# A change to a kernel

A Trainium2 kernel in raw Bass. Each change is traced through the code before it is run; then its result is given, and at the end why.

## The inputs

From the reference program:

~~~python
D_MODEL = 1024
BATCH = 1
SEQ = 256
DEPTH = 2
D_MIX = D_MODEL
POOL_WIDTH = D_MIX // 4
POOL_WINDOWS = (2, 4, 8, 16)
POOL_GROUP = POOL_WIDTH // len(POOL_WINDOWS)
QK_NOPE = 128
QK_ROPE = 64
V_HEAD = 128
ATTN_WIDTH = D_MIX - POOL_WIDTH
N_HEADS = ATTN_WIDTH // V_HEAD
Q_LORA = 384
KV_LORA = 256
IN_WIDTH = POOL_WIDTH + Q_LORA + KV_LORA + QK_ROPE
ROPE_THETA = 10000.0
Q_BLOCK = 128
N_EXPERTS = 64
TOP_K = 8
N_GROUPS = 8
TOPK_GROUPS = 4
D_EXPERT = D_MODEL // 4
ROUTED_SCALE = 2.5
DISPATCH_BLOCK = 256
DEEPNORM_ALPHA = (2.0 * DEPTH) ** 0.25
DEEPNORM_BETA = (8.0 * DEPTH) ** -0.25
LN_EPS = 1e-5
RMS_EPS = 1e-6
kernel_name = "hybrid_pool_mla_moe_deepnorm_adaln"
_drawn_inputs = setup_inputs
def setup_inputs(seed: int = 0) -> dict:
    key = jax.random.key(seed)
    ks = jax.random.split(key, 26)
    L, D, E, F = DEPTH, D_MODEL, N_EXPERTS, D_EXPERT
    def nrm(k, shape, scale):
        return jax.random.normal(k, shape, jnp.float32) * scale
    return {
        "x": nrm(ks[0], (BATCH, SEQ, D), 1.0),
        "c": nrm(ks[1], (BATCH, D), 1.0),
        "positions": (jnp.arange(SEQ, dtype=jnp.int32)[None, :]
                      + jax.random.randint(ks[2], (BATCH, 1), 0, 4096, dtype=jnp.int32)),
        "w_ada": nrm(ks[3], (L, D, 6 * D), D ** -0.5),
        "b_ada": nrm(ks[4], (L, 6 * D), 0.01),
        "w_in": nrm(ks[5], (L, D, IN_WIDTH), D ** -0.5),
        "q_norm_g": 1.0 + nrm(ks[6], (L, Q_LORA), 0.01),
        "kv_norm_g": 1.0 + nrm(ks[7], (L, KV_LORA), 0.01),
        "w_uq": nrm(ks[8], (L, Q_LORA, N_HEADS * (QK_NOPE + QK_ROPE)), Q_LORA ** -0.5),
        "w_ukv": nrm(ks[9], (L, KV_LORA, N_HEADS * (QK_NOPE + V_HEAD)), KV_LORA ** -0.5),
        "w_pool": nrm(ks[10], (L, len(POOL_WINDOWS), POOL_GROUP, POOL_GROUP), POOL_GROUP ** -0.5),
        "pool_scale": 1.0 + nrm(ks[11], (L, POOL_WIDTH), 0.1),
        "w_out": nrm(ks[12], (L, D_MIX, D), DEEPNORM_BETA * D_MIX ** -0.5),
        "ln1_g": 1.0 + nrm(ks[13], (L, D), 0.01),
        "ln1_b": nrm(ks[14], (L, D), 0.01),
        "w_router": nrm(ks[15], (L, D, E), D ** -0.5),
        "router_bias": nrm(ks[16], (L, E), 0.01),
        "w_exp_gate": nrm(ks[17], (L, E, D, F), D ** -0.5),
        "w_exp_up": nrm(ks[18], (L, E, D, F), D ** -0.5),
        "w_exp_down": nrm(ks[19], (L, E, F, D), DEEPNORM_BETA * F ** -0.5),
        "w_sh_gate": nrm(ks[20], (L, D, F), D ** -0.5),
        "w_sh_up": nrm(ks[21], (L, D, F), D ** -0.5),
        "w_sh_down": nrm(ks[22], (L, F, D), DEEPNORM_BETA * F ** -0.5),
        "ln2_g": 1.0 + nrm(ks[23], (L, D), 0.01),
        "ln2_b": nrm(ks[24], (L, D), 0.01),
    }
def setup_inputs(seed=0):
    import zlib
    import numpy as np
    out = dict(_drawn_inputs(seed))
    spreads = {}
    factors = {'q_norm_g': 7.072, 'kv_norm_g': 4.11}
    for name, (base, spread) in spreads.items():
        noise = np.random.default_rng([zlib.crc32(name.encode()), seed]).standard_normal(out[name].shape)
        drawn = base * np.exp(spread * noise) if base else spread * noise
        out[name] = __import__('jax').numpy.asarray(drawn.astype(out[name].dtype))
    for name, factor in factors.items():
        out[name] = (out[name] * factor).astype(out[name].dtype)
    return out
~~~

## The kernel

This version passes the check below. Parts that the changes do not touch are left out, as marked.

~~~python
from contextlib import ExitStack
import numpy as np
import concourse.bass as bass
from concourse import mybir
P = 128
F32 = mybir.dt.float32
F32R = mybir.dt.float32r
I32 = mybir.dt.int32
ALU = mybir.AluOpType
ACT = mybir.ActivationFunctionType
AX_X = mybir.AxisListType.X
NT = 2
T = NT * P
D = 1024
KT = D // P
L = 2
assert L == 2
WINDOWS = (2, 4, 8, 16)
POOL = 256
QL, KVL, ROPE, NOPE, VH = 384, 256, 64, 128, 128
HALF = ROPE // 2
H = 6
INW = POOL + QL + KVL + ROPE
HW = INW // 2
QW = NOPE + ROPE
E, NG, TOPG, TOPK = 64, 8, 4, 8
F = 256
FT = F // P
PAIR_UNIT = P // 2
QUAD_UNIT = P // 4
RING = 4
SLOTS = 6
HEAD = 2
FORCED = (4, 2)
CYCLES = 10
CYCLE = 6
NROUNDS = HEAD + 2 * CYCLES
assert 2 * HEAD + CYCLES * CYCLE == E
PAIR_RANKS = ((0, 2, 16, 4, 14, 6, 8, 10, 18, 12, 20, 22), (0, 18, 16, 4, 10, 6, 8, 14, 2, 12, 20, 22))
QUAD_RANKS = ((44, 56, 60, 40, 32, 52, 48, 24, 28, 36), (28, 56, 60, 40, 32, 52, 48, 44, 24, 36))
ALPHA = (2.0 * L) ** 0.25
LN_EPS, RMS_EPS = 1e-5, 1e-6
ROUTED = 2.5
SCALE = float(QW) ** -0.5
NEG = -1e30
ADA_W = 2048
ADA_BUFS = 4
ADA_JOBS = ((None, 0, 8), (None, 24, 32))
NEXT_JOB = 16
CHUNKS = 4
CHUNK_W = 2 * D // CHUNKS
P0_W = KT * CHUNK_W
WIN_ORDER = (5, 6, 7, 0, 1, 2, 3, 4)
TWO_PI_PARTS = (6.28125, 0.0019350051879882812, 3.0199159819567396e-07)
MAGIC = 12582912.0
SLOT_W = 3 * KT * F
W2_W = 3456
B0 = 1
MAXB = B0 + L * ((HEAD + CYCLES) * (T // PAIR_UNIT) + CYCLES * (T // QUAD_UNIT))
C_ID = 0
C_MASK = C_ID + P
C_UP = C_MASK + 3 * P
C_ONE = C_UP + P
C_IOTA = C_ONE + P
C_FREQ = C_IOTA + PAIR_UNIT
C_LT = C_FREQ + HALF
C_KEY = C_LT + NG * NG
C_KEYC = C_KEY + L * E
C_NUM = C_KEYC + L
C_ORDER = C_NUM + 1
C_WEIGHT = C_ORDER + L * E
C_STEP = C_WEIGHT + E
C_SEL = C_STEP + T // QUAD_UNIT
C_SEL4 = C_SEL + 1
C_N = C_SEL4 + 4
# ... lines 76 to 86 left out
        order = [r + g for r in PAIR_RANKS[l][:HEAD] for g in range(2)]
        weight = [1.0] * (2 * HEAD)
        for quad, pair in zip(QUAD_RANKS[l], PAIR_RANKS[l][HEAD:]):
# ... lines 90 to 116 left out
def decoder_trunk(nc, x, c, positions, w_ada, b_ada, w_in, q_norm_g, kv_norm_g, w_uq, w_ukv, w_pool,
                  pool_scale, w_out, ln1_g, ln1_b, w_router, router_bias, w_exp_gate, w_exp_up,
                  w_exp_down, w_sh_gate, w_sh_up, w_sh_down, ln2_g, ln2_b, consts_dram, band_dram, out):
    mod_dram = nc.dram_tensor("mod_rows", (L, 6 * D), F32, kind="Internal").ap()
    ds = bass.ds
    with ExitStack() as ctx:
        ctx.enter_context(nc.allow_non_contiguous_dma(reason="short vectors laid on partitions"))
        def sb(name, cols, dt=F32, rows=P):
            return ctx.enter_context(nc.sbuf_tensor(name, [rows, cols], dt))
        def sem(name):
            return ctx.enter_context(nc.semaphore(name))
        ring = sb("ring", RING * SLOT_W)
        w1_at = -(-nc.sbuf_base // 32) * 32
        w1 = sb("w1", 2 * NT * D + SLOT_W)
# ... lines 131 to 134 left out
        scat = ctx.enter_context(nc.sbuf_tensor("scat", [P, T + 2 * D + NT * P], F32R))
        probs = nc.alloc_sbuf_tensor_at("probs", [P, H * 3 * P], F32, offset=scat_at)
        idg = ctx.enter_context(nc.sbuf_tensor("idg", [P, 8 + P + 8], F32R))
# ... lines 138 to 160 left out
        ukv3 = ring[:, ADA_BUFS * ADA_W:ADA_BUFS * ADA_W + 2 * H * 256].rearrange("p (k n) -> p k n", k=2)
        router3 = router_sb[:, :].rearrange("p (k e) -> p k e", k=KT)
        ident = const[:, C_ID:C_ID + P]
        mask = const[:, C_MASK:C_MASK + 3 * P]
        upper = const[:, C_UP:C_UP + P]
        steady = const[:, C_MASK:C_MASK + 4 * P]
        ones = const[:, C_ONE:C_ONE + P]
        freq = const[:, C_FREQ:C_FREQ + HALF]
        one_of_32 = const[:, C_SEL:C_SEL + 1]
        one_of_4 = const[:, C_SEL4:C_SEL4 + 4]
        g2_col, b2_col = colk[:, 0:KT], colk[:, KT:2 * KT]
        slot_at = [(ring, k * SLOT_W) for k in range(RING)] + [(flex, 0), (w1, 2 * NT * D)]
        UP_AT = [KT * F] * 4 + [2 * KT * F, KT * F]
        DOWN_AT = [2 * KT * F] * 4 + [KT * F, 2 * KT * F]
        def part_w(s, first, n):
            tensor, base = slot_at[s]
            return tensor[:, base + first:base + first + n]
        def gate_w(s):
            return part_w(s, 0, KT * F).rearrange("p (k f) -> p k f", k=KT)
        def up_w(s):
            return part_w(s, UP_AT[s], KT * F).rearrange("p (k f) -> p k f", k=KT)
        def down_w(s):
            return part_w(s, DOWN_AT[s], KT * F).rearrange("p (k d) -> p k d", k=FT)
        c32v = c32[:, :].rearrange("p (k n) -> p k n", k=KT)
        ada_at = [ring[:, i * ADA_W:(i + 1) * ADA_W] for i in range(3)] + [w1[:, 4 * ADA_W:5 * ADA_W]]
        ada = [a.rearrange("p (g n) -> p g n", g=4) for a in ada_at]
        def p0_chunk(c):
            base = c * P0_W if c < 3 else 2 * SLOT_W + NT * INW
            return ring[:, base:base + P0_W].rearrange("p (k h n) -> p k h n", k=KT, h=2)
# ... lines 190 to 192 left out
        def carve(n):
            at[0] += n
            return ring[:, at[0] - n:at[0]]
# ... lines 196 to 214 left out
        PT = temp[:, 768:1536].rearrange("p (b n) -> p b n", b=2)
        junk = temp[:, 1536:1536 + QL]
        mt = [0]
        def moe(n):
            mt[0] += n
            return w2[:, mt[0] - n:mt[0]]
        hTb = moe(KT * P).rearrange("p (k n) -> p k n", k=KT)
        ST = scat[:, 0:T]
        y_hi, y_lo = scat[:, T:T + D], scat[:, T + D:T + 2 * D]
        S = scat[:, T + 2 * D:].rearrange("p (j n) -> p j n", j=NT)
# ... lines 225 to 229 left out
        R = moe(NT * E).rearrange("p (j e) -> p j e", j=NT)
# ... lines 231 to 233 left out
        TW = 8 + P
# ... lines 235 to 242 left out
        def rt(i, n=NT * E):
            return mod_rows[:, i:i + n]
# ... lines 245 to 251 left out
        G = rt(256).rearrange("p (j e) -> p j e", j=NT)
# ... lines 253 to 292 left out
        ps = ctx.enter_context(nc.psum_tensor("ps", [P, 8, 512], F32))
        acc1 = rows[:, 0:ADA_W]
        acc3 = ps[:, 0:4, :].rearrange("p (j h) n -> p j h n", j=NT)
        MOD_BANK = (None, 6, 7)
        LAT_BANK = (4, 5, 7)
        X2_BANK = ((4, 5), (5, 7))
        JOB_BANK = (2, 3, 4, 5, 7)
        B_F, B_T, B_0, B_1 = 4, 5, 6, 7
        P0_COL = 448
        GATE_BANK, GATE_COL = (1, 3), (NT * E, 0)
# ... lines 303 to 319 left out
        gu_landed = [[sem(f"gu_landed{half}_{i}") for i in range(SLOTS // 2)] for half in range(2)]
        down_landed = [sem(f"down_landed{i}") for i in range(SLOTS // 2)]
        def passed(eng):
            eng.sem_inc(s["waits_passed"], 1)
        def btab_value(eng, r):
            return eng.value_load(btab[0:1, ds(r, 1)], min_val=B0, max_val=MAXB)
        def blocks(eng, r):
            begin = btab_value(eng, r)
            return begin, btab_value(eng, r + 1)
        def placed(eng, place):
            return eng.value_load(otab[0:1, ds(place, 1)], min_val=0, max_val=E - 1)
        block = ctx.enter_context(nc.Block())
        def start_counts(eng, counts="", twice="", ones=()):
            for n in counts.split():
                eng.sem_inc(s[n], B0)
            for n in twice.split():
                eng.sem_inc(s[n], 2 * B0)
            for one in ones:
                eng.sem_inc(one, 1)
        @block.sync
        def _(sp):
            sp.dma_start(c8, c.rearrange("b (k p) -> (b k) p", p=P)).then_inc(s["c_in"], 16)
            for i, src in enumerate((ln2_g, ln2_b)):
                sp.dma_start(gb16[i * KT:(i + 1) * KT, :], src[0:1, :].rearrange("a (k p) -> (a k) p", p=P)).then_inc(s["c_in"], 16)
            sp.dma_start(const[:, :], consts_dram).then_inc(s["consts_in"], 16)
            sp.dma_start(posi, positions.rearrange("b (j p) -> p (b j)", p=P)).then_inc(s["pos_in"], 16)
            sp.dma_start(x3, x.rearrange("b (j p) d -> p (b j) d", p=P)).then_inc(s["x_in"], 16)
            def ada_tiles(l, part, kts):
                for kt in kts:
                    n = ADA_JOBS[l][part] + kt
                    sp.wait_ge(ada_used[n % ADA_BUFS], n // ADA_BUFS + 1)
                    src = w_ada[ds(l, 1), kt * P:(kt + 1) * P, part * ADA_W:(part + 1) * ADA_W]
                    sp.dma_start(ada[n % ADA_BUFS], src.rearrange("a p (g n) -> p (a g) n", g=4)).then_inc(ada_landed[n % ADA_BUFS], 16)
            def next_tiles(kts):
                for kt in kts:
                    n = NEXT_JOB + kt
                    sp.wait_ge(ada_used[n % ADA_BUFS], n // ADA_BUFS + 1)
                    src = w_ada[1:2, kt * P:(kt + 1) * P, 0:ADA_W]
                    sp.dma_start(ada_at[n % ADA_BUFS], src.rearrange("a p n -> p (a n)")).then_inc(ada_landed[n % ADA_BUFS], 16)
            def ada_bias(l, part):
                sp.wait_ge(s["bias_zeroed"], l + 1)
                src = b_ada[ds(l, 1), part * ADA_W:(part + 1) * ADA_W]
                sp.dma_start(mod_bias[part][0:P:32, :], src.rearrange("a (g n) -> (a g) n", g=4)).then_inc(s["bias_in"], 16)
            def store_mod(l, part):
                sp.wait_ge(s["mod_val_ready"], l * 2 + part)
                dst = mod_dram[ds(l, 1), part * ADA_W:(part + 1) * ADA_W].rearrange("a (g n) -> (a g) n", g=4)
                sp.dma_start(dst, mod_val[part][0:P:32, :]).then_inc(s["mod_written"], 16)
            def lay(w, l):
                return w[ds(l, 1)]
            def load_gate_up(l, half, slots, experts):
                dst, w = ((gate_w, w_exp_gate), (up_w, w_exp_up))[half]
                for slot, e in zip(slots, experts):
                    src = w[ds(l, 1), ds(e, 1)].rearrange("a b (p k) f -> p (a b k) f", k=KT)
                    sp.dma_start(dst(slot), src).then_inc(gu_landed[half][slot // 2], 16)
            def load_down(l, slots, experts):
                for slot, e in zip(slots, experts):
                    sp.dma_start(down_w(slot), w_exp_down[ds(l, 1), ds(e, 1)].rearrange("a b (p k) d -> p (a b k) d", k=FT)).then_inc(down_landed[slot // 2], 16)
            def row(dst, src, sm_):
                sp.dma_start(dst, src.to_broadcast([P, D])).then_inc(sm_, 16)
            def load_w_in(l, first, end, piece):
                src = lay(w_in, l).rearrange("a (k p) n -> p (a k) n", p=P)
                sp.dma_start(win3[:, first:end, :], src[:, first:end, :]).then_inc(win_landed[piece], 16)
            def vectors(l):
                sp.dma_start(colv[:, 0:3], lay(q_norm_g, l).rearrange("a (k p) -> p (a k)", p=P)).then_inc(s["vec_in"], 16)
                sp.dma_start(colv[:, 3:5], lay(kv_norm_g, l).rearrange("a (k p) -> p (a k)", p=P)).then_inc(s["vec_in"], 16)
                sp.dma_start(colv[:, 5:7], lay(pool_scale, l).rearrange("a (k p) -> p (a k)", p=P)).then_inc(s["vec_in"], 16)
            def load_pool(l):
                for g in range(2):
                    sp.dma_start(wpool3[:, g, :], w_pool[ds(l, 1), 2 * g:2 * g + 2].rearrange("a g c d -> (a g c) d")).then_inc(s["wpool_in"], 16)
            def load_uq(l):
                sp.dma_start(uq3, lay(w_uq, l).rearrange("a (k p) n -> p (a k) n", p=P)).then_inc(s["uq_in"], 16)
            def load_ukv(l):
                sp.dma_start(ukv3, lay(w_ukv, l).rearrange("a (k p) n -> p (a k) n", p=P)).then_inc(s["ukv_in"], 16)
            sp.wait_ge(s["acc0_zeroed"], 1)
# ... lines 394 to 397 left out
            for l in range(L):
                def mod_row(dst, m, sm_):
                    row(dst, mod_dram[ds(l, 1), m * D:(m + 1) * D], sm_)
                if l == 0:
                    for ck in range(CHUNKS):
                        for half in range(2):
                            kts = slice(half * KT // 2, (half + 1) * KT // 2)
                            for h in range(2):
                                first = h * D + ck * CHUNK_W // 2
                                src = w_ada[0:1, :, first:first + CHUNK_W // 2].rearrange("a (k p) n -> p (a k) n", p=P)
                                sp.dma_start(p0_chunk(ck)[:, kts, h, :], src[:, kts, :]).then_inc(p0_landed[2 * ck + half], 16)
                        load_w_in(0, 2 * ck, 2 * ck + 2, ck)
                    sp.dma_start(band_sb, band_dram).then_inc(s["band_in"], 16)
                    vectors(0)
                    load_uq(0)
                    load_pool(0)
                    sp.wait_ge(s["p0_done"], 3)
                    load_ukv(0)
                    ada_tiles(0, 1, (0, 1, 2, 3))
                    ada_bias(0, 1)
                    ada_bias(0, 2)
                else:
                    quads, used = btab_value(sp, NROUNDS - 1), btab_value(sp, NROUNDS)
                    sp.wait_ge(s["down_done"], quads * 2)
                    passed(sp)
                    load_w_in(1, 5, 8, 3)
                    ada_tiles(1, 1, (0, 1, 2, 3))
                    load_ukv(1)
                    sp.wait_ge(s["gath_done"], (used + 1) * 2)
                    passed(sp)
                    load_w_in(1, 0, 3, 0)
                    load_w_in(1, 3, 5, 1)
                    sp.wait_ge(s["layer_ready"], 1)
                    ada_bias(1, 1)
                    ada_bias(1, 2)
                    vectors(1)
                    sp.dma_start(band_sb, band_dram).then_inc(s["band_in"], 16)
                    load_uq(1)
                    load_pool(1)
                    ada_tiles(1, 1, (4, 5, 6, 7))
                    ada_tiles(1, 2, (0, 1, 2, 3))
                sp.wait_ge(s["proj_done"], (l + 1) * NT)
                def load_w_out(first, end):
                    src = lay(w_out, l).rearrange("a (k p) n -> p (a k) n", p=P)
                    sp.dma_start(wout3[:, first:end, :], src[:, first:end, :]).then_inc(s["wout_in"], 16)
                if l == 0:
                    ada_tiles(0, 1, (4, 5))
                load_w_out(0, 4)
                load_w_out(4, 8)
# ... lines 447 to 455 left out
                for dst, src in ((g1_col, lay(ln1_g, l)), (b1_col, lay(ln1_b, l))):
                    sp.dma_start(dst, src.rearrange("a (p k) -> p (a k)", k=KT)).then_inc(s["cols_in"], 16)
                sp.wait_ge(s["jobs_done"], (l + 1) * 12)
                sp.dma_start(rbias, lay(router_bias, l).to_broadcast([P, E])).then_inc(s["rbias_in"], 16)
# ... lines 460 to 474 left out
                if l:
                    row(lng_row, lay(ln1_g, l), s["rows1_in"])
                    row(lnb_row, lay(ln1_b, l), s["rows1_in"])
                for dst, m in ((sc2_col, 4), (sh2_col, 3)):
                    sp.dma_start(dst, mod_dram[ds(l, 1), m * D:(m + 1) * D].rearrange("a (p k) -> p (a k)", k=KT)).then_inc(s["cols_in"], 16)
                if l == 0:
                    next_tiles((5, 6, 7))
                sp.wait_ge(s["pv_ready"], (l + 1) * H)
                sp.dma_start(gate_w(3), lay(w_sh_gate, l).rearrange("a (p k) f -> p (a k) f", k=KT)).then_inc(s["sh_landed"], 16)
                sp.dma_start(up_w(3), lay(w_sh_up, l).rearrange("a (p k) f -> p (a k) f", k=KT)).then_inc(s["sh_landed"], 16)
                sp.dma_start(down_w(3), lay(w_sh_down, l).rearrange("a (k p) d -> p (a k) d", p=P)).then_inc(s["sh_landed"], 16)
                if l == 0:
                    for n in range(NEXT_JOB + 4, NEXT_JOB + 7):
                        sp.wait_ge(ada_used[n % ADA_BUFS], n // ADA_BUFS + 2)
                else:
                    for n in range(ADA_JOBS[1][2] + 4, ADA_JOBS[1][2] + 7):
                        sp.wait_ge(ada_used[n % ADA_BUFS], n // ADA_BUFS + 2)
                for half in range(2):
                    load_gate_up(l, half, (0,), (0,))
                load_down(l, (0,), (0,))
                load_down(l, (1,), (1,))
                if l == 0:
                    for half in range(2):
                        load_gate_up(l, half, (2,), (2,))
                    load_down(l, (2,), (2,))
                sp.wait_ge(s["x1_ready"], (l + 1) * NT)
                mod_row(g_row, 5, s["rows2_in"])
                row(lng_row, lay(ln2_g, l), s["rows2_in"])
                row(lnb_row, lay(ln2_b, l), s["rows2_in"])
                sp.wait_ge(s["otab_ready"], l + 1)
                passed(sp)
                if l == 0:
                    later = [placed(sp, 2 * HEAD + g) for g in range(2)]
                    for half in range(2):
                        load_gate_up(l, half, (5,), later[1:])
                    sp.wait_ge(s["sh_up_done"], l + 1)
                    passed(sp)
                    for slot, e in ((3, 3), (4, later[0])):
                        for half in range(2):
                            load_gate_up(l, half, (slot,), (e,))
                    load_down(l, (5,), later[1:])
                    sp.wait_ge(s["sh_free"], l + 2)
                    passed(sp)
                    load_down(l, (3,), (3,))
                    sp.wait_ge(s["gates_split"], 2 * l + 2)
                    passed(sp)
                    load_down(l, (4,), later[:1])
                else:
                    experts = [placed(sp, FORCED[l] + g) for g in range(2)]
                    for half in range(2):
                        load_gate_up(l, half, (2,), experts[:1])
                    sp.wait_ge(s["sh_up_done"], l + 1)
                    passed(sp)
                    for half in range(2):
                        load_gate_up(l, half, (3,), experts[1:])
                    load_down(l, (2,), experts[:1])
                    sp.wait_ge(s["sh_free"], l + 2)
                    passed(sp)
                    load_down(l, (3,), experts[1:])
                    sp.wait_ge(s["gates_split"], 2 * l + 2)
                    passed(sp)
                    experts = [placed(sp, 2 * HEAD + g) for g in range(2)]
                    for half in range(2):
                        load_gate_up(l, half, (4, 5), experts)
                    load_down(l, (4, 5), experts)
                sp.wait_ge(s["table_ready"], l + 2)
                passed(sp)
                def refill(l, q, used_round, place):
                    used = btab_value(sp, used_round + 1)
                    experts = [placed(sp, place + g) for g in range(2)]
                    slots = (2 * q, 2 * q + 1)
                    sp.wait_ge(s["gate_done"], used)
                    passed(sp)
                    load_gate_up(l, 0, slots, experts)
                    sp.wait_ge(s["gu_done"], used)
                    passed(sp)
                    load_gate_up(l, 1, slots, experts)
                    sp.wait_ge(s["down_done"], used * 2)
                    passed(sp)
                    load_down(l, slots, experts)
                refill(l, 0, 0, 2 * HEAD + 2)
                refill(l, 1, 1, 2 * HEAD + 4)
                with sp.Fori(1, CYCLES) as i:
                    refill(l, 2, i * 2 + HEAD - 2, i * CYCLE + 2 * HEAD)
                    refill(l, 0, i * 2 + HEAD - 2, i * CYCLE + 2 * HEAD + 2)
                    refill(l, 1, i * 2 + HEAD - 1, i * CYCLE + 2 * HEAD + 4)
            for j in range(NT):
# ... lines 562 to 567 left out
        def _(pe):
# ... lines 569 to 577 left out
            def keep_busy(bank, n, width=512):
                for _ in range(n):
                    mm(ps[:, bank, 0:width], ident, steady[:, 0:width], start=True, stop=True)
            def modulation(l, part, kts):
                for kt in kts:
                    n = ADA_JOBS[l][part] + kt
                    pe.wait_ge(ada_landed[n % ADA_BUFS], (n // ADA_BUFS + 1) * 16)
                    passed(pe)
                    for g in range(4):
                        last = mm(ps[32 * g:32 * g + 32, MOD_BANK[part], :], c32v[:, kt, :], ada[n % ADA_BUFS][:, g, :],
                                  start=kt == 0, stop=kt == KT - 1)
                    last.then_inc(ada_used[n % ADA_BUFS], 1)
            def column_sums(acc, part):
                for g in range(4):
                    last = mm(ps[32 * g:32 * g + 32, MOD_BANK[part], :], ones[:, 0:32], acc[:, g * 512:(g + 1) * 512],
                              start=True, stop=True)
                return last
            def project_in(kt, j, first, end):
                for half in range(2):
                    last = mm(ps[:, 2 * j + half, 0:HW], xT3[:, kt, j * P:(j + 1) * P],
                              win3[:, kt, half * HW:(half + 1) * HW], start=first, stop=end)
                if end:
                    last.then_inc(s["proj_done"], 1)
            loads = [0] * (SLOTS // 2)
            for l in range(L):
                if l == 0:
                    def turn_x(c):
                        if c >= 2:
                            pe.wait_ge(s["xT_ready"], 2 * (c - 1))
                        for kt in (2 * c, 2 * c + 1):
                            for j in range(NT):
                                last = tr(ps[:, 4 + c % 2, (kt % 2) * T + j * P:(kt % 2) * T + (j + 1) * P],
                                          x3[:, j, kt * P:(kt + 1) * P], ident)
                        last.then_inc(s["xT_done"], 1)
# ... lines 612 to 615 left out
                    def turn_chunk(c):
                        pe.wait_ge(s["p0_done"], c + 1)
                        for i in range(2):
                            for h in range(2):
                                at_col = c * CHUNK_W + h * CHUNK_W // 2 + i * P
                                last = mm(ps[:, 7, h * KT + 2 * c + i:h * KT + 2 * c + i + 1], acc0[:, at_col:at_col + P],
                                          ones[:, 0:1], start=True, stop=True)
                        last.then_inc(s["p0_columns"], 1)
# ... lines 624 to 637 left out
                    def turn_x2(j):
                        pe.wait_ge(s["n2_ready"], j + 1)
                        if j:
                            pe.wait_ge(s["xT_ready"], 2 * KT)
                        tv = t3[:, j, :].rearrange("p (k q) -> p k q", k=KT)
                        for upper_half in (1, 0):
                            for k in range(4):
                                last = tr(ps[:, X2_BANK[j][upper_half], k * P:(k + 1) * P], tv[:, 4 * upper_half + k, :], ident)
                            last.then_inc(s["xT_done"], 1)
# ... lines 647 to 687 left out
                def job_bank(n):
                    if n in (5, 6):
                        pe.wait_ge(s["jobsD_ready"], l * 2 + n - 4)
                    elif n >= 7:
                        pe.wait_ge(s["jobsA_ready"], l * 10 + n - 6)
                    return ps[:, JOB_BANK[n % 5], :]
# ... lines 694 to 744 left out
                def turn_probs(h):
                    pe.wait_ge(s["probs_ready"], l * H + h + 1)
                    for i in range(3):
                        last = tr(ps[:, h, i * P:(i + 1) * P], sP[:, h, i * P:(i + 1) * P], ident)
                    last.then_inc(s["pT_done"], 1)
# ... lines 750 to 774 left out
                def mix(j, half):
                    for kt in range(KT):
                        last = mm(acc3[:, j, half, :], xT3[:, kt, j * P:(j + 1) * P],
                                  wout3[:, kt, half * 512:(half + 1) * 512], start=kt == 0, stop=kt == KT - 1)
                    last.then_inc(s["mix_done"], 1)
                def turn_normed(j):
                    pe.wait_ge(s["t_ready"], l * NT + j + 1)
                    tv = t3[:, j, :].rearrange("p (q k) -> p k q", k=KT)
                    for kt in range(KT):
                        tr(ps[:, 4 + kt // 2, (kt % 2) * T + j * P:(kt % 2) * T + (j + 1) * P],
                           tv[:, kt, :], ident).then_inc(s["h2T_done"], 1)
# ... lines 786 to 796 left out
                def shared(w, bank, f, kts=range(KT)):
                    for kt in kts:
                        last = mm(ps[:, bank, f * T:(f + 1) * T], w[:, kt, f * P:(f + 1) * P], xT3[:, kt, :],
                                  start=kt == 0, stop=kt == KT - 1)
                    return last
                def logits(j, kt):
                    return mm(ps[:, 1, j * E:(j + 1) * E], xT3[:, kt, j * P:(j + 1) * P], router3[:, kt, :],
                              start=kt == 0, stop=kt == KT - 1)
                def shared_gate(j, f):
                    at_col = GATE_COL[j] + f * P
                    for kt in range(KT):
                        last = mm(ps[:, GATE_BANK[j], at_col:at_col + P], gate_w(3)[:, kt, f * P:(f + 1) * P],
                                  xT3[:, kt, j * P:(j + 1) * P], start=kt == 0, stop=kt == KT - 1)
                    return last
# ... lines 811 to 849 left out
                mm(ps[0:1, 0, 5 * E:6 * E], const[0:E, C_NUM:C_NUM + 1], place[0:E, :], start=True, stop=True).then_inc(s["order_done"], 1)
                shared(up_w(3), 2, 1, range(4, KT)).then_inc(s["sh_up_done"], 1)
                def gather(half):
                    q = slice(half * 512, (half + 1) * 512)
                    for j in range(NT):
                        for part in (hx_hi, hx_lo):
                            last = mm(ps[:, B_0 + half, :], S[:, j, :], part[:, j, q],
                                      start=j == 0 and part is hx_hi, stop=j == NT - 1 and part is hx_lo)
                    last.then_inc(s["gath_done"], 1)
                def turn_gathered(b, half):
                    pe.wait_ge(s["G_ready"], (b + l) * 2 + half + 1)
                    passed(pe)
                    for k in range(4):
                        c = 4 * half + k
                        last = tr(ps[:, B_1 - half, k * P:(k + 1) * P], G_sb[:, c * P:(c + 1) * P], ident)
                    last.then_inc(s["gT_done"], 1)
                def turned(b):
                    for j in range(NT):
                        last = mm(ps[:, B_T, j * TW:(j + 1) * TW], S[:, j, :], turn_by[j], start=True, stop=True)
                    last.then_inc(s["ST_done"], 1)
# ... lines 870 to 877 left out
                for j in reversed(range(NT)):
                    if j == 0:
# ... lines 880 to 888 left out
                        passed(pe)
                    for f in range(FT):
                        for half in range(2):
                            last = mm(acc3[:, j, half, :], shmid[:, f, j * P:(j + 1) * P],
                                      down_w(3)[:, f, half * 512:(half + 1) * 512], start=f == 0, stop=f == FT - 1)
                last.then_inc(s["sh_free"], 1)
                pe.wait_ge(s["table_ready"], l + 2)
                passed(pe)
                end = btab_value(pe, 0)
                for rd in range(NROUNDS):
                    if rd < HEAD:
                        pairs = (rd,)
                    else:
                        pairs = (2, 0) if (rd - HEAD) % 2 == 0 else (1,)
                    slots = [2 * q + g for q in pairs for g in range(2)]
                    for q in pairs:
                        loads[q] += 1
                    begin, end = end, btab_value(pe, rd + 1)
                    unit = P // len(slots)
                    for q in pairs:
                        pe.wait_ge(gu_landed[0][q], loads[q] * 32)
                    passed(pe)
                    with pe.Fori(begin, end) as b:
                        pe.wait_ge(s["hT_ready"], (b + l + 1) * 2)
                        pe.wait_ge(s["y1_ready"], b)
                        passed(pe)
                        def project(weights, bank):
                            for kt in range(KT):
                                for g, k in enumerate(slots):
                                    last = mm(ps[unit * g:unit * g + unit, bank, 0:F], hTb[:, kt, unit * g:unit * g + unit],
                                              weights(k)[:, kt, :], start=kt == 0, stop=kt == KT - 1)
                            return last
                        project(gate_w, B_F).then_inc(s["gate_done"], 1)
                        for q in pairs:
                            pe.wait_ge(gu_landed[1][q], loads[q] * 32)
                        passed(pe)
                        last = project(up_w, B_1)
                        last.then_inc(s["gu_done"], 1)
                        pe.wait_ge(s["S_ready"], b + 2 * l + 3)
                        gather(0)
# ... lines 929 to 934 left out
                        def down(half, bank):
                            for f in range(FT):
                                for g, k in enumerate(slots):
                                    last = mm(ps[unit * g:unit * g + unit, bank, :], midT[:, f, unit * g:unit * g + unit],
                                              down_w(k)[:, f, half * 512:(half + 1) * 512], start=f == 0, stop=f == FT - 1)
                            last.then_inc(s["down_done"], 1)
                        for q in pairs:
                            pe.wait_ge(down_landed[q], loads[q] * 32)
                        passed(pe)
                        pe.wait_ge(s["midT_ready"], b + 1)
# ... lines 945 to 965 left out
        def _(act):
            fn = nc.scalar.activation
            tables = [0]
            def table_for(function):
                act.wait_ge(s["table_warm"], tables[0])
                fn(warm, eps_ln, function).then_inc(s["table_warm"], 1)
                tables[0] += 1
# ... lines 973 to 979 left out
            for l in range(L):
# ... lines 981 to 987 left out
                else:
                    table_for(ACT.Sqrt)
                    for j in range(NT):
# ... lines 991 to 993 left out
                        for i, kt in enumerate(WIN_ORDER):
                            if i in (0, 3):
                                act.wait_ge(s["xT_done"], CHUNKS + 2 * j + (1 if i == 0 else 2))
                            fn(xT3[:, kt, j * P:(j + 1) * P], ps[:, X2_BANK[j][kt // 4], (kt % 4) * P:(kt % 4 + 1) * P], ACT.Identity,
                               scale=modl[:, KT + kt:KT + kt + 1], bias=modl[:, kt:kt + 1]).then_inc(s["xT_ready"], 1)
# ... lines 999 to 1020 left out
                for n in range(2, 12):
# ... lines 1022 to 1027 left out
                    else:
                        j, hh = divmod(n - 8, 2)
                        dst, src = v3[:, j, hh * 3 * VH:(hh + 1) * 3 * VH], b[:, 0:3 * VH]
                    fn(dst, src, ACT.Copy).then_inc(s["jobsA_ready"], 1)
                act.wait_ge(s["qrT_done"], l + 1)
                fn(qrT3.rearrange("p h t -> p (h t)"), ps[:, 0:2, :].rearrange("p b n -> p (b n)")[:, 0:3 * T], ACT.Copy).then_inc(s["qrT_ready"], 1)
                def exps(h):
                    act.wait_ge(s["s_ready"], l * H + h + 1)
                    fn(sP[:, h, 0:P], sP[:, h, 0:P], ACT.Exp, scale=SCALE, bias=nmx[:, h, 0:1], accum_out=sm[:, h, 0:1])
                    fn(sP[:, h, P:3 * P], sP[:, h, P:3 * P], ACT.Exp, scale=SCALE, bias=nmx[:, h, 1:2],
                       accum_out=sm[:, h, 1:2]).then_inc(s["exp_ready"], 1)
                def mixed(h):
                    act.wait_ge(s["pv_done"], l * H + h + 1)
                    fn(xT3[:, 2 + h, :], ps[:, h, 0:T], ACT.Copy).then_inc(s["pv_ready"], 1)
# ... lines 1042 to 1052 left out
                def norm(j):
                    table_for(ACT.Sqrt)
                    act.wait_ge(s["ln_stats"], l * 2 * NT + j + 1)
                    fn(std[:, j:j + 1], mv[:, j, 1:2], ACT.Sqrt, bias=eps_ln).then_inc(s["ln_std"], 1)
                norm(0)
                act.wait_ge(s["mix_done"], l * 4 + 2)
                for kt in range(KT):
                    act.wait_ge(s["h2T_done"], l * NT * KT + (kt | 1) + 1)
# ... lines 1061 to 1076 left out
                def gathered(b, half):
                    act.wait_ge(s["gath_done"], (b + l) * 2 + half + 1)
                    passed(act)
                    fn(G_sb[:, half * 512:(half + 1) * 512], ps[:, B_0 + half, :], ACT.Copy).then_inc(s["G_ready"], 1)
                def gathered_T(b, half):
                    act.wait_ge(s["gT_done"], (b + l) * 2 + half + 1)
                    passed(act)
                    fn(hTb[:, 4 * half:4 * half + 4, :], ps[:, B_1 - half, :].rearrange("p (k n) -> p k n", k=4), ACT.Copy).then_inc(s["hT_ready"], 1)
# ... lines 1085 to 1115 left out
        def _(pool):
# ... lines 1117 to 1123 left out
            for l in range(L):
                def one_hot(count, n):
                    shape = [P, NT, n, P // n]
                    iota = const[:, C_IOTA:C_IOTA + P // n].unsqueeze(1).unsqueeze(1).to_broadcast(shape)
                    eng.tensor_tensor(S.rearrange("p j (g n) -> p j g n", g=n), iota,
                                      Rc[:, :, 0:n].unsqueeze(3).to_broadcast(shape), ALU.subtract).then_inc(s["dist_ready"], 1)
                    pool.wait_ge(s["dist_ready"], count)
                    passed(pool)
                    return eng.tensor_scalar(S, S, 0.0, None, ALU.is_equal)
# ... lines 1133 to 1153 left out
                one_hot(first + 2 * l + 1, 2).then_inc(s["S_ready"], 1)
                pool.wait_ge(s["gates_split"], 2 * l + 2)
                passed(pool)
                for g in range(2):
# ... lines 1158 to 1193 left out
        def _(dve):
# ... lines 1195 to 1197 left out
            def plink(ins):
                links[1] += 1
                ins.then_inc(s["dve_link"], 1)
                dve.wait_ge(s["dve_link"], links[1])
# ... lines 1202 to 1208 left out
            plink(ins)
            def reduce_angle(dst, quarter):
                plink(v.tensor_scalar(turns, ang, 0.15915494309189535, 0.25 * quarter, ALU.mult, ALU.add))
                plink(v.tensor_scalar(turns, turns, MAGIC, None, ALU.add))
                plink(v.tensor_scalar(turns, turns, -MAGIC, None, ALU.add))
                src = ang
                for part in TWO_PI_PARTS:
                    plink(v.scalar_tensor_tensor(dst, turns, -part, src, ALU.mult, ALU.add))
                    src = dst
                if quarter:
                    plink(v.tensor_scalar(dst, dst, 1.5707963267948966, None, ALU.add))
                return v.tensor_scalar(dst, dst, 3.1415925, -3.1415925, ALU.min, ALU.max)
# ... lines 1221 to 1224 left out
            for l in range(L):
                def link(ins, own=False):
                    links[1] += 1
                    ins.then_inc(s["dve_link"], 1)
                    dve.wait_ge(s["dve_link"], links[1])
                    if own:
                        passed(dve)
# ... lines 1232 to 1245 left out
                def summed_part(part, acc, kts):
                    for kt in kts:
                        n = ADA_JOBS[l][part] + kt
                        buf, tile = n % ADA_BUFS, ada_at[n % ADA_BUFS]
                        dve.wait_ge(ada_landed[buf], (n // ADA_BUFS + 1) * 16)
                        passed(dve)
                        if kt == 0:
                            ins = v.tensor_scalar(acc, tile, c32v[:, kt, 0:1], None, ALU.mult)
                        else:
                            ins = v.scalar_tensor_tensor(acc, tile, c32v[:, kt, 0:1], acc, ALU.mult, ALU.add)
                        ins.then_inc(ada_used[buf], 1)
                        dve.wait_ge(ada_used[buf], n // ADA_BUFS + 2)
                def next_part(kts):
                    for kt in kts:
                        n = NEXT_JOB + kt
                        buf = n % ADA_BUFS
                        dve.wait_ge(ada_landed[buf], (n // ADA_BUFS + 1) * 16)
                        ins = v.scalar_tensor_tensor(acc0[:, :], ada_at[buf], c32v[:, kt, 0:1], acc0[:, :], ALU.mult, ALU.add)
                        ins.then_inc(ada_used[buf], 1)
                        dve.wait_ge(ada_used[buf], n // ADA_BUFS + 2)
                def project_out():
                    dve.wait_ge(s["proj_done"], (l + 1) * NT)
                    v.tensor_copy(proj3[:, 1, :].rearrange("p (b n) -> p b n", b=2), ps[:, 2:4, 0:HW]).then_inc(s["projD_ready"], 1)
                def latents(j):
                    dve.wait_ge(s["std_ready"], l * NT + j + 1)
                    link(v.reciprocal(ssq[:, j, :], rms[:, j, :]))
                    for a, n, k in ((POOL, QL, 0), (POOL + QL, KVL, 1)):
                        ins = v.tensor_scalar(proj3[:, j, a:a + n], proj3[:, j, a:a + n], ssq[:, j, k:k + 1], None, ALU.mult)
                    ins.then_inc(s["lat_ready"], 1)
# ... lines 1275 to 1343 left out
                def scores(h):
                    dve.wait_ge(s["scores_done"], l * H + h + 1)
                    link(v.tensor_tensor(sP[:, h, :], ps[:, h, 0:3 * P], mask, ALU.add))
                    v.reduce_max(mx[:, h, 0:1], sP[:, h, 0:P], AX_X)
                    link(v.reduce_max(mx[:, h, 1:2], sP[:, h, P:3 * P], AX_X))
                    v.tensor_scalar(nmx[:, h, :], mx[:, h, :], -SCALE, None, ALU.mult).then_inc(s["s_ready"], 1)
# ... lines 1350 to 1357 left out
                def norm_stats(j, done):
                    for half in range(2):
                        q = slice(half * 512, (half + 1) * 512)
                        if done is not None:
                            dve.wait_ge(done, (l * NT + j) * 2 + half + 1)
                        link(v.tensor_tensor(t3[:, j, q], acc3[:, j, half, :], g_row[:, q], ALU.mult))
                        link(v.scalar_tensor_tensor(t3[:, j, q], x3[:, j, q], ALPHA, t3[:, j, q], ALU.mult, ALU.add))
                        ins = v.bn_stats(bn[:, j, 6 * half:6 * half + 6], t3[:, j, q])
                    link(ins, own=True)
                    v.bn_aggr(mv[:, j, :], bn[:, j, :]).then_inc(s["ln_stats"], 1)
                def normalise(j, count):
                    dve.wait_ge(s["ln_std"], count)
                    link(v.reciprocal(rstd[:, j:j + 1], std[:, j:j + 1]))
                    return v.tensor_scalar(t3[:, j, :], t3[:, j, :], mv[:, j, 0:1], rstd[:, j:j + 1], ALU.subtract, ALU.mult)
                def norm_x2(j):
                    link(v.tensor_tensor(x3[:, j, :], t3[:, j, :], lng_row, ALU.mult))
                    return v.tensor_tensor(x3[:, j, :], x3[:, j, :], lnb_row, ALU.add)
# ... lines 1375 to 1390 left out
                normalise(1, l * 2 * NT + 2).then_inc(s["t_ready"], 1)
                dve.wait_ge(s["mix_done"], (l + 1) * 4)
                for kt in range(KT):
                    dve.wait_ge(s["h2T_done"], (l * NT + 1) * KT + (kt | 1) + 1)
# ... lines 1395 to 1455 left out
                dve.wait_ge(s["shsil_ready"], l + 1)
                dve.wait_ge(s["sh_up_done"], l + 1)
                v.tensor_tensor(shmid.rearrange("p k t -> p (k t)"), shsil, ps[:, 2, :], ALU.mult).then_inc(s["shmid_ready"], 1)
                if l == 0:
# ... lines 1460 to 1484 left out
                link(ins)
                v.tensor_copy(G2[:, 0], G).then_inc(s["gates_split"], 1)
                dve.wait_ge(s["gates_split"], 2 * l + 1)
                v.tensor_tensor(G2[:, 1], G, G2[:, 0].bitcast(F32), ALU.subtract).then_inc(s["gates_split"], 1)
                dve.wait_ge(s["table_ready"], l + 2)
                passed(dve)
                def turned(b):
                    dve.wait_ge(s["ST_done"], b + l + 1)
                    passed(dve)
                    for g in range(4):
                        q = slice(g * QUAD_UNIT, (g + 1) * QUAD_UNIT)
                        parts_of_gate = ps[q, B_T, P:P + 16].rearrange("p (s g) -> p g s", g=4)
                        v.tensor_reduce(gslot[q, :], parts_of_gate[:, g, :], AX_X, ALU.add)
                    return v.tensor_copy(ST.rearrange("p (j n) -> p j n", j=NT),
                                         ps[:, B_T, 0:2 * (P + 16)].rearrange("p (j n) -> p j n", j=NT)[:, :, 0:P])
                def parts(b, half, bank):
                    hi, lo = (y[:, half * 512:(half + 1) * 512] for y in (y_hi, y_lo))
                    dve.wait_ge(s["down_done"], b * 2 + half + 1)
                    v.tensor_copy(hi, ps[:, bank, :]).then_inc(s["hi_ready"], 1)
                    dve.wait_ge(s["hi_ready"], b * 2 + half + 1)
                    return v.tensor_tensor(lo, ps[:, bank, :], hi.bitcast(F32), ALU.subtract)
                with dve.Fori(0, NROUNDS) as r:
                    begin, end = blocks(dve, r)
                    with dve.Fori(begin, end) as b:
                        dve.wait_ge(s["scat_done"], b)
                        turned(b).then_inc(s["ST_ready"], 1)
                        dve.wait_ge(s["sil_ready"], b + 1)
                        dve.wait_ge(s["gu_done"], b + 1)
                        dve.wait_ge(s["midT_done"], b)
                        dve.wait_ge(s["ST_ready"], b + 1)
                        passed(dve)
                        v.scalar_tensor_tensor(mid, ps[:, B_1, 0:F], gslot, sil, ALU.mult, ALU.mult).then_inc(s["mid_ready"], 1)
                        dve.wait_ge(s["midT_done"], b + 1)
                        dve.wait_ge(s["down_done"], b * 2)
                        v.tensor_copy(midT.rearrange("p k n -> p (k n)"), ps[:, B_T, 0:FT * P]).then_inc(s["midT_ready"], 1)
                        parts(b, 0, B_0).then_inc(s["y0_ready"], 1)
                        parts(b, 1, B_F).then_inc(s["y1_ready"], 1)
# ... lines 1522 to 1550 left out
_INS = ["x", "c", "positions", "w_ada", "b_ada", "w_in", "q_norm_g", "kv_norm_g", "w_uq", "w_ukv", "w_pool",
        "pool_scale", "w_out", "ln1_g", "ln1_b", "w_router", "router_bias", "w_exp_gate", "w_exp_up",
        "w_exp_down", "w_sh_gate", "w_sh_up", "w_sh_down", "ln2_g", "ln2_b"]
def kernel(**inputs):
# ... lines 1555 to 1559 left out
    for name in _INS + ["consts", "band"]:
        a = np.ascontiguousarray({"consts": consts, "band": band}[name] if name in ("consts", "band") else inputs[name])
        arrays[f"in_{name}"] = a
        args.append(nc.dram_tensor(f"in_{name}", a.shape, mybir.dt.from_np(a.dtype), kind="ExternalInput").ap())
    out = nc.dram_tensor("out_x", (1, T, D), F32, kind="ExternalOutput").ap()
# ... lines 1565 to 1568 left out
~~~

## The check

Each version is built for the chip and then run in the instruction-level simulator with its race detector on. The run must end, and the outputs must be finite and agree with the reference within bounds. A version can fail by a data race, a semaphore race, a deadlock, NaN or inf, wrong values, a read of memory that it has not written, or a refusal by the build. The simulator fills memory that was never written with NaN and refuses most reads of bytes that still belong to an earlier tile.

## Change 1, to the kernel above

~~~diff
--- before.py
+++ after.py
@@ -170,6 +170,8 @@
         one_of_4 = const[:, C_SEL4:C_SEL4 + 4]
         g2_col, b2_col = colk[:, 0:KT], colk[:, KT:2 * KT]
         slot_at = [(ring, k * SLOT_W) for k in range(RING)] + [(flex, 0), (w1, 2 * NT * D)]
+        PAIR_SLOTS = ((0, 1), (2, 5), (3, 4))
+        PAIR_OF = {slot: q for q, pair in enumerate(PAIR_SLOTS) for slot in pair}
         UP_AT = [KT * F] * 4 + [2 * KT * F, KT * F]
         DOWN_AT = [2 * KT * F] * 4 + [KT * F, 2 * KT * F]
         def part_w(s, first, n):
@@ -370,10 +372,10 @@
                 dst, w = ((gate_w, w_exp_gate), (up_w, w_exp_up))[half]
                 for slot, e in zip(slots, experts):
                     src = w[ds(l, 1), ds(e, 1)].rearrange("a b (p k) f -> p (a b k) f", k=KT)
-                    sp.dma_start(dst(slot), src).then_inc(gu_landed[half][slot // 2], 16)
+                    sp.dma_start(dst(slot), src).then_inc(gu_landed[half][PAIR_OF[slot]], 16)
             def load_down(l, slots, experts):
                 for slot, e in zip(slots, experts):
-                    sp.dma_start(down_w(slot), w_exp_down[ds(l, 1), ds(e, 1)].rearrange("a b (p k) d -> p (a b k) d", k=FT)).then_inc(down_landed[slot // 2], 16)
+                    sp.dma_start(down_w(slot), w_exp_down[ds(l, 1), ds(e, 1)].rearrange("a b (p k) d -> p (a b k) d", k=FT)).then_inc(down_landed[PAIR_OF[slot]], 16)
             def row(dst, src, sm_):
                 sp.dma_start(dst, src.to_broadcast([P, D])).then_inc(sm_, 16)
             def load_w_in(l, first, end, piece):
@@ -484,7 +486,7 @@
                 sp.dma_start(up_w(3), lay(w_sh_up, l).rearrange("a (p k) f -> p (a k) f", k=KT)).then_inc(s["sh_landed"], 16)
                 sp.dma_start(down_w(3), lay(w_sh_down, l).rearrange("a (k p) d -> p (a k) d", p=P)).then_inc(s["sh_landed"], 16)
                 if l == 0:
-                    for n in range(NEXT_JOB + 4, NEXT_JOB + 7):
+                    for n in range(NEXT_JOB + 4, NEXT_JOB + 8):
                         sp.wait_ge(ada_used[n % ADA_BUFS], n // ADA_BUFS + 2)
                 else:
                     for n in range(ADA_JOBS[1][2] + 4, ADA_JOBS[1][2] + 7):
@@ -497,52 +499,39 @@
                     for half in range(2):
                         load_gate_up(l, half, (2,), (2,))
                     load_down(l, (2,), (2,))
+                if l == 0:
+                    sp.wait_ge(s["mix_done"], 4)
+                    for half in range(2):
+                        load_gate_up(l, half, (5,), (3,))
+                    load_down(l, (5,), (3,))
                 sp.wait_ge(s["x1_ready"], (l + 1) * NT)
                 mod_row(g_row, 5, s["rows2_in"])
                 row(lng_row, lay(ln2_g, l), s["rows2_in"])
                 row(lnb_row, lay(ln2_b, l), s["rows2_in"])
                 sp.wait_ge(s["otab_ready"], l + 1)
                 passed(sp)
-                if l == 0:
-                    later = [placed(sp, 2 * HEAD + g) for g in range(2)]
-                    for half in range(2):
-                        load_gate_up(l, half, (5,), later[1:])
-                    sp.wait_ge(s["sh_up_done"], l + 1)
-                    passed(sp)
-                    for slot, e in ((3, 3), (4, later[0])):
-                        for half in range(2):
-                            load_gate_up(l, half, (slot,), (e,))
-                    load_down(l, (5,), later[1:])
-                    sp.wait_ge(s["sh_free"], l + 2)
-                    passed(sp)
-                    load_down(l, (3,), (3,))
-                    sp.wait_ge(s["gates_split"], 2 * l + 2)
-                    passed(sp)
-                    load_down(l, (4,), later[:1])
-                else:
+                if l:
                     experts = [placed(sp, FORCED[l] + g) for g in range(2)]
                     for half in range(2):
-                        load_gate_up(l, half, (2,), experts[:1])
-                    sp.wait_ge(s["sh_up_done"], l + 1)
-                    passed(sp)
-                    for half in range(2):
-                        load_gate_up(l, half, (3,), experts[1:])
-                    load_down(l, (2,), experts[:1])
-                    sp.wait_ge(s["sh_free"], l + 2)
-                    passed(sp)
-                    load_down(l, (3,), experts[1:])
-                    sp.wait_ge(s["gates_split"], 2 * l + 2)
-                    passed(sp)
-                    experts = [placed(sp, 2 * HEAD + g) for g in range(2)]
-                    for half in range(2):
-                        load_gate_up(l, half, (4, 5), experts)
-                    load_down(l, (4, 5), experts)
+                        load_gate_up(l, half, (2, 5), experts)
+                    load_down(l, (2, 5), experts)
+                later = [placed(sp, 2 * HEAD + g) for g in range(2)]
+                sp.wait_ge(s["sh_up_done"], l + 1)
+                passed(sp)
+                for half in range(2):
+                    load_gate_up(l, half, (3, 4), later)
+                sp.wait_ge(s["sh_free"], l + 2)
+                passed(sp)
+                load_down(l, (3,), later[:1])
+                sp.wait_ge(s["gates_split"], 2 * l + 2)
+                passed(sp)
+                load_down(l, (4,), later[1:])
                 sp.wait_ge(s["table_ready"], l + 2)
                 passed(sp)
                 def refill(l, q, used_round, place):
                     used = btab_value(sp, used_round + 1)
                     experts = [placed(sp, place + g) for g in range(2)]
-                    slots = (2 * q, 2 * q + 1)
+                    slots = PAIR_SLOTS[q]
                     sp.wait_ge(s["gate_done"], used)
                     passed(sp)
                     load_gate_up(l, 0, slots, experts)
@@ -900,7 +889,7 @@
                         pairs = (rd,)
                     else:
                         pairs = (2, 0) if (rd - HEAD) % 2 == 0 else (1,)
-                    slots = [2 * q + g for q in pairs for g in range(2)]
+                    slots = [k for q in pairs for k in PAIR_SLOTS[q]]
                     for q in pairs:
                         loads[q] += 1
                     begin, end = end, btab_value(pe, rd + 1)
~~~

### Trace

1. The hunks in order.
   - Hunk 1 adds `PAIR_SLOTS = ((0, 1), (2, 5), (3, 4))` and its inverse `PAIR_OF`.
   - Hunk 2 indexes `gu_landed` and `down_landed` by `PAIR_OF[slot]`.
   - Hunk 3 makes the layer 0 wait cover n = 20..23, so `ada_used[3]` is included.
   - Hunk 4 loads expert 3 into slot 5 after `mix_done` 4. It replaces the two per-layer branches by layer 1 loads of slots 2 and 5 and common loads of slots 3 and 4. `refill` takes `PAIR_SLOTS[q]`.
   - Hunk 5 gives the PE the same slots. The diff does not touch the start of layer 1 on the sync queue.

2. Memory of each slot. `SLOT_W` = 3*8*256 = 6144. Slots 0..3 are ring columns 0, 6144, 12288 and 18432 onward. Slot 4 is `(flex, 0)`. Slot 5 is `(w1, 2 * NT * D)` = w1 columns 4096..10240. With `UP_AT[5]` = 2048 and `DOWN_AT[5]` = 4096, its gate is w1 4096..6144, up is 6144..8192 and down is 8192..10240. The fourth ada buffer is `w1[:, 4 * ADA_W:5 * ADA_W]` = 8192..10240, exactly the bytes of `down_w(5)`.

3. Do experts and slots still agree? In layer 0, round 0 has pair 0 with experts 0, 1. Round 1 has pair 1, slots [2, 5], with experts 2, 3. Round 2 has pairs (2, 0), slots [3, 4, 0, 1]: places 4, 5 come from `later` and places 6, 7 from `refill(l, 0, 0, 2 * HEAD + 2)`. Round 3 has slots [2, 5] with places 8, 9. In layer 1, places 2, 3 go to slots 2, 5 and places 4, 5 to slots 3, 4. The assignment holds.

4. Do the landing counts agree? In layer 0, pair 1 gets 16 from slot 2 and 16 from slot 5 per half, and the PE waits for `loads[1] * 32` = 32. Pair 2 gets 16 + 16 from slots 3 and 4. Each refill adds 32. The counts match, and `PAIR_OF` leaves slots 0 and 1 on pair 0 for any left-out load of slot 1.

5. Hunk 3: can layer 0 load `down_w(5)` over ada tile 23? The wait for n = 23 is `ada_used[3]` >= 23 // 4 + 2 = 7. The DVE increments it with the instruction that reads the tile, in `next_part`, so that read has finished. The place of the DVE's call is left out, so whether this wait could block cannot be read here. Tile 23 itself is issued earlier by `next_tiles((5, 6, 7))`.

6. Early slot 5 gate and up in layer 0. These write w1 4096..8192. Wherever `wout3` lies, `mix_done` 4 comes from the last of the four `mix` groups, so its reads have completed. Other views of w1 are defined in left-out lines and nothing is concluded about them.

7. Slots 3 and 4. Gate and up of slot 3 follow `sh_up_done`, after the shared gate and up matmuls. Down of slot 3 follows `sh_free`. Slot 4 keeps the layer 0 guards `sh_up_done` and `gates_split`. In layer 1 its gate and up loads move ahead of `gates_split`; the contents of `flex` in that interval are left out.

8. Layer 1 slot 5 down over ada tile 39. The printed wait covers n = 36..38 only. The `sc2_col` load reads part 2 of `mod_dram`, which needs the whole modulation sum, and `otab_ready` is later still. That dependency suggests tile 39 is consumed, though the storing lines are partly left out.

9. The end of layer 0, where slot ownership has changed. `NROUNDS` = 2 + 20 = 22, so the last round is rd = 21. (21 - 2) % 2 = 1 gives pairs (1,). Before the change its slots were [2, 3]; now they are [2, 5]. Round 20 uses [3, 4, 0, 1].

10. What loads slot 5 for round 21? It is the last `Fori` trip, i = 9: `refill(l, 1, 19, 62)`. It waits for `down_done` >= btab[20]*2, which covers rounds through 19, then issues `load_down` into slots (2, 5). The second DMA writes w1 8192..10240 and raises `down_landed[1]`. The sync queue never waits for that landing.

11. What does the sync queue do next? At l = 1, `quads` = btab[NROUNDS - 1] = btab[21], the first block of round 21. `sp.wait_ge(s["down_done"], quads * 2)` therefore proves rounds 0..20 complete and says nothing of round 21. Next come `load_w_in(1, 5, 8, 3)` and `ada_tiles(1, 1, (0, 1, 2, 3))`. `ADA_JOBS[1][1]` = 24, so n = 24, 25, 26, 27.

12. Does another wait hold n = 27? Its buffer is 27 % 4 = 3, and its guard is `ada_used[3]` >= 27 // 4 + 1 = 7. That is the value reached once tile 23 was consumed, which hunk 3 already waited for long before. The guard passes immediately. The DMA writes `ada[3]`, w1 8192..10240, which is `down_w(5)`.

13. Who uses those bytes? In round 21 the PE's `down(half, bank)` reads `down_w(k)` for k = 5 in every block from btab[21] to btab[22]. The wait that covers round 21's gate and up reads, `gath_done` >= (used + 1) * 2, stands after the ada tiles. No printed wait orders tile 27 after these reads.

14. Would an empty round 21 remove the conflict? The PE reads would vanish, yet the `load_down` write of step 10 and the tile 27 write still touch the same bytes. Both are DMAs from SP. The Trainium skill's page on DMA says that two DMAs through the same engine or queue are not ordered in their writes, and that the completion semaphore is the ordering available. `down_done` for round 20 is not that semaphore.

15. Was this placement safe before? Slot 5 belonged to pair 2, last used in round 20, exactly what the `quads` wait covers. Slots 2 and 3 were the live ones in round 21 and neither contains w1. The re-pairing breaks that assumption.

16. Remaining early layer 1 writes. Tiles 24..26 go to ring 0..6144, slot 0, and `ukv3` goes to ring 8192..11264, slot 1. Both slots are free after round 20. Nothing more is found there.

17. Weighing. The firm fault is the unordered write of ada tile 27 over slot 5's down weights, against PE reads of round 21 and against the refill's own write. It needs no special timing for a race detector. Wrong values could follow, but the unordered access comes first. The possible faults in left-out views of `flex` and w1, or a block at the new `ada_used[3]` wait, are only possible. The forecast is a data race at the turn from layer 0 to layer 1.

Verdict before the run: it fails with a data race (chance of passing: 4 in 100).

### Result

The version failed with a data race.

~~~text
RaceCondition: Single-core race (core 0)
WRITE(w1) without proper synchronization with prior op WRITE(w1) that updates gu_landed0_1 to 352, but this WRITE only waited on gu_landed0_1 >= 320. Both are SDMA packets (numbered per (queue, engine) ring, over the whole run, in the order their producers registered them): prior is packets on HWDGE queue of SP (qSPDynamicHW) engines 0,1,2,3,4,5,6,7,8,9,10,11,12,13,14,15 (#269 on engine 0); current is packets on HWDGE queue of SP (qSPDynamicHW) engines 0,1,2,3,4,5,6,7,8,9,10,11,12,13,14,15 (#274 on engine 0): same ring (engine 0), but no packet from #269 up to (not including) #274 carries DMB  [cut]
Prior Instruction I-525 :  SP DMACopy out=[dt.float32@w1_set+4096:[[10240, 128], [1, 2048]], R64[SP_bcreg0_lo:SP_bcreg0_hi]] in=[dt.float32@in_w_exp_gate_set:R[SP_tmp_523][[2048, 128], [1, 2048]], R64[SP_bcreg0_lo:SP_bcreg0_hi]] queue=qSPDynamicHW mode=Copy oob_is_err=True cce_op=AluOpType.bypass single_packet=False ant_dge_precooked=True  update:S[gu_landed0_1]+=16
Current Instruction I-560 :  SP DMACopy out=[dt.float32@w1_set+4800:[[10240, 128], [960, 3], [1, 960]]] in=[dt.float32@in_w_in_set+1597440:[[960, 128], [122880, 3], [1, 960]]] queue=qSPDynamicHW mode=Copy oob_is_err=True cce_op=AluOpType.bypass single_packet=False ant_dge_precooked=True  update:S[win_landed3]+=16
~~~

## Trying a fix

The earlier write is I-525, a slot 5 gate load into `w1` columns 4096..6144 that raises `gu_landed0_1` to 352. The current write is I-560, `load_w_in(1, 5, 8, 3)`, on columns 4800..7680, ordered only after 320. The line is cut after "DMB". 352 is (1 + `CYCLES`) * 32, the last refill of pair 1, for round 21. `PAIR_SLOTS` moved slot 5 into that pair, but the `quads` wait ends at round 20. Up (6144..8192) overlaps this load too, gate overlaps `load_w_in(1, 3, 5, 1)`, and down (8192..10240) is hit by ada tile 27. A repair must order all three after pair 1's landings and round 21's reads. Delaying them on the sync queue keeps the pairing. Tiles 24..26 and `ukv3` touch only slots 0 and 1 and may stay.

~~~diff
--- before.py
+++ after.py
@@ -423,10 +423,15 @@
                     sp.wait_ge(s["down_done"], quads * 2)
                     passed(sp)
-                    load_w_in(1, 5, 8, 3)
-                    ada_tiles(1, 1, (0, 1, 2, 3))
+                    ada_tiles(1, 1, (0, 1, 2))
                     load_ukv(1)
                     sp.wait_ge(s["gath_done"], (used + 1) * 2)
                     passed(sp)
                     load_w_in(1, 0, 3, 0)
+                    for landed in (gu_landed[0][1], gu_landed[1][1], down_landed[1]):
+                        sp.wait_ge(landed, (1 + CYCLES) * 32)
+                    sp.wait_ge(s["down_done"], used * 2)
+                    passed(sp)
+                    load_w_in(1, 5, 8, 3)
+                    ada_tiles(1, 1, (3,))
                     load_w_in(1, 3, 5, 1)
                     sp.wait_ge(s["layer_ready"], 1)
~~~

The three landing waits count the first loads and ten refills of pair 1, 352 each, and `down_done` at `used * 2` closes every slot 5 read, so the three kinds of overlapping write become ordered even if round 21 is empty. No printed PE wait before that point needs a layer 1 load, so a deadlock is unlikely. The main risk is a hidden second fault: the earlier layer 1 loads of slots 4 and 5 over left-out views of `flex` or `w1`. Chance of passing: 73 in 100.

The patched version passed the check.

The run confirms that the reported race is gone; the patched version was not run on a chip. The patch cures the fault and keeps the pairing. "A repair must order all three" behind round 21's reads asks too much: the w_in pieces touch gate and up only, so `gu_done` at `used` with the landing waits would do. The patch gives up their overlap with round 21's down matmuls. No run tested tile 27's move alone.

## Why change 1 failed

The deciding rule is in the message and in the Trainium skill's DMA page: one queue does not order the writes of two DMAs, a wait on the completion semaphore does. Before the change pair 1 was slots 2 and 3, both in `ring`, and slot 5 was in pair 2, last used in round 20, so the `quads` wait covered slot 5. A chip would be exposed too: weights of the last refill can land late over w_in, or w_in can replace weights that round 21 still reads.

The trace in hindsight. The forecast was right. Steps 9 to 15 decided it: slot 5 is live in round 21 while the `quads` wait ends at round 20.

The reported pair is another one. Step 11 names `load_w_in(1, 5, 8, 3)` but never places it.

Step 16 is false: "Nothing more is found there". `load_w_in(1, 5, 8, 3)` also writes over slot 5 and is issued before tile 27. The definition of `win3` is not printed; the message supplies the address.

Tile 27 over `down_w(5)` is a second fault by the code. The message does not report it, and the patched version orders it too.

Steps 5 to 8 rested partly on left-out lines. The patched version keeps those edits, so the simulator did not object to the `ada_used[3]` wait, the early slot 4 loads or tile 39.

To carry over. When slots are re-paired across rounds, list which memory the last round now holds, and check every load at the start of the next layer that writes any of that memory against waits that cover that round's reads of those bytes and the landing of its refill.
